# A change to a kernel

A Trainium2 kernel in raw Bass. Each change is traced through the code before it is run; then its result is given, and at the end why.

## The inputs

From the reference program:

~~~python
D_MODEL = 1024
BATCH = 1
SEQ = 256
DEPTH = 2
GRID_W = 64
CTX_LEN = 256
Q_BLOCK = 128
ROPE_THETA = 10000.0
EPS = 1e-6
N_MOD = 6
MLA_HEADS = 8
MLA_NOPE = 64
MLA_ROPE = 32
MLA_V = 64
MLA_Q_RANK = 384
MLA_KV_RANK = 256
POOL_WINDOWS = (2, 4, 8, 16)
POOL_WIDTH = 512
POOL_GROUP = POOL_WIDTH // len(POOL_WINDOWS)
MIX0_IN = MLA_Q_RANK + MLA_KV_RANK + MLA_ROPE + POOL_WIDTH
MIX0_OUT = MLA_HEADS * MLA_V + POOL_WIDTH
GQA_HEADS = 8
GQA_KV_HEADS = 2
GQA_HEAD_DIM = 128
GQA_GROUP = GQA_HEADS // GQA_KV_HEADS
GQA_Q_W = GQA_HEADS * GQA_HEAD_DIM
GQA_KV_W = GQA_KV_HEADS * GQA_HEAD_DIM
D_FF = 2816
CONV_W = 3
N_EVEN = (DEPTH + 1) // 2
N_ODD = DEPTH // 2
DEPTH_2 = 1
DA_HEADS = 8
DA_HEAD_DIM = 64
DA_V_DIM = 2 * DA_HEAD_DIM
DA_QK_W = DA_HEADS * 2 * DA_HEAD_DIM
DA_V_W = DA_HEADS * DA_V_DIM
DIL_PAIRS = ((128, 1), (512, 4), (2048, 16))
DIL_HEADS_PER_GROUP = 4
DIL_HEADS = DIL_HEADS_PER_GROUP * len(DIL_PAIRS)
DIL_HEAD_DIM = 64
DIL_W = DIL_HEADS * DIL_HEAD_DIM
def setup_inputs(seed=0):
    out = dict(first_inputs(seed))
    for name, value in second_inputs(seed + 1).items():
        if name != "x":
            out[name + "_2"] = value
    return out
def setup_inputs(seed=0):
    import zlib
    import numpy as np
    out = dict(_drawn_inputs(seed))
    spreads = {}
    factors = {'mla_g_q': 8.0,
     'mla_g_kv': 2.669,
     'gqa_g_q': 8.0,
     'gqa_g_k': 8.0,
     'ffn_conv_b': 3.477,
     'lambda_q1_2': 29.016,
     'lambda_k1_2': 56.424,
     'lambda_q2_2': 200.0,
     'lambda_k2_2': 3.51,
     'g_post_ffn2_2': 3.256}
    for name, (base, spread) in spreads.items():
        noise = np.random.default_rng([zlib.crc32(name.encode()), seed]).standard_normal(out[name].shape)
        drawn = base * np.exp(spread * noise) if base else spread * noise
        out[name] = __import__('jax').numpy.asarray(drawn.astype(out[name].dtype))
    for name, factor in factors.items():
        out[name] = (out[name] * factor).astype(out[name].dtype)
    return out
~~~

## The kernel

This version passes the check below. Parts that the changes do not touch are left out, as marked.

~~~python
from contextlib import ExitStack
import numpy as np
import concourse.bass as bass
from concourse import mybir
F32 = mybir.dt.float32
F32R = mybir.dt.float32r
I32 = mybir.dt.int32
ALU = mybir.AluOpType
ACT = mybir.ActivationFunctionType
AX = mybir.AxisListType
P = 128
D = 1024
KD = D // P
T = 256
TT = 2 * T
EPS = 1e-6
FF = 2816
NFF = FF // P
PAIRS = NFF // 2
STRIPE = 2048
RING = 3
MLA_H, NOPE, ROPE, MLA_QK = 8, 64, 32, 96
QR, KVR = 384, 256
MLA_SCALE = float(MLA_QK) ** -0.5
GQA_SCALE = 128.0 ** -0.5
B2_SCALE = 0.125
LAMBDA_INIT = 0.2
DIL_OUT = 4
WINDOWS = (2, 4, 8, 16)
PAD = 8
NEG = -1e30
def stripes():
    out, at = [], {}
    def add(stage, items):
        at[stage] = len(out)
        out.extend(items)
    def columns(name, layer, starts):
        return [(name, layer, "cols", c) for c in starts]
# ... lines 39 to 46 left out
    add("mix_in", columns("mix0_w_in", 0, (0, 256, 512, 672, 928)))
    add("mix_out", columns("mix0_w_out", 0, range(0, D, 256)))
    add("ffn0", ffn("ffn_w_up", "ffn_w_down", 0))
    add("gqa_in", columns("gqa_w_in", 0, range(0, 1536, 256)))
    add("gqa_out", columns("gqa_w_out", 0, range(0, D, 256)))
    add("ffn1", ffn("ffn_w_up", "ffn_w_down", 1))
    add("ffn2", ffn("w_gu1_2", "w_down1_2", 0))
# ... lines 54 to 62 stand in the diff
STRIPES, AT = stripes()
def need(eng, sem, value):
    if isinstance(value, int) and value <= 0:
        return
    eng.wait_ge(sem, value)
def build(nc, a, out):
    ctx = ExitStack()
    with ctx:
        def sem(name):
            return ctx.enter_context(nc.semaphore(name))
# ... lines 73 to 99 left out
        U2 = sb("U2", [P, 2112])
        a_hi = nc.alloc_sbuf_tensor_at("a_hi", [P, 2, TT], F32R, offset=u2_at)
        a_lo = nc.alloc_sbuf_tensor_at("a_lo", [P, 2, TT], F32R, offset=u2_at + 8 * TT)
        def view(at, *shape):
            n = int(np.prod(shape))
            v = U[:, at:at + n]
            names = "abcd"[:len(shape)]
            if len(shape) == 1:
                return v
            return v.rearrange(f"p ({' '.join(names)}) -> p {' '.join(names)}",
                               **{names[i]: shape[i] for i in range(1, len(shape))})
# ... lines 111 to 130 left out
        q_gqa = view(5632, 8, T)
        k_gqa = view(7680, 2, TT)
# ... lines 133 to 139 left out
        ka = view(5120, 8, T)
        yb = ka
        qd = view(3584, 6, T)
        kd = view(7168, 6, T)
        va = view(8704, 2, D)
        vd = view(10752, 2, 768)
# ... lines 146 to 152 stand in the diff
        row_max, row_neg, row_sum, row_inv = (
            small[:, 8 * i:8 * i + 8].rearrange("p (h r) -> p h r", h=2) for i in range(4))
        lam, g_sub = small[:, 32:40], small[:, 40:41]
        psum = ctx.enter_context(nc.psum_tensor("psum", [P, 8, TT], F32))
        def bank2(b):
            return psum[:, b, :].rearrange("p (s t) -> p s t", s=2)
        raw_in = [sem(f"raw_in{i}") for i in range(RING)]
        hi_made, lo_made = sem("hi_made"), sem("lo_made")
        stripe_started = sem("stripe_started")
        base_in, rows_in, par_in, small_in = (sem(n) for n in ("base_in", "rows_in", "par_in", "small_in"))
# ... lines 163 to 174 left out
        q_sums, k_sums, q_rot, q_copied, k_copied, q_roped = (
            sem(n) for n in ("q_sums", "k_sums", "q_rot", "q_copied", "k_copied", "q_roped"))
        at_s, at_mx, at_e, at_rs, at_pn, at_t, at_pt, at_o, at_hi, at_lo = (
            sem(n) for n in ("at_s", "at_mx", "at_e", "at_rs", "at_pn", "at_t", "at_pt", "at_o", "at_hi", "at_lo"))
        pool_pads, pool_seq, pool_d, pool_sums, pool_hi, pool_lo = (
            sem(n) for n in ("pool_pads", "pool_seq", "pool_d", "pool_sums", "pool_hi", "pool_lo"))
        o_sums, o_evac = sem("o_sums"), sem("o_evac")
        f_g, f_u, f_d, f_mid, f_left, f_conv, f_silu, f_prod, f_ahi, f_alo, f_x = (
            sem(n) for n in ("f_g", "f_u", "f_d", "f_mid", "f_left", "f_conv", "f_silu", "f_prod",
                             "f_ahi", "f_alo", "f_x"))
        gi_sums, gi_evac, gi_sq, gi_rot, gi_std, gi_fix = (
            sem(n) for n in ("gi_sums", "gi_evac", "gi_sq", "gi_rot", "gi_std", "gi_fix"))
        tb_seq, tb_ang, tb_sin = sem("tb_seq"), sem("tb_ang"), sem("tb_sin")
# ... lines 188 to 194 stand in the diff
                 (T, "post", 32, 0, 0), (T, "gain", 40, 0, 0), (T, "post", 48, 0, 0)]
        def chunks(n):
            return KD if NORMS[n][0] == TT else KD // 2
# ... lines 198 to 208 left out
        def block_cols(s):
            return slice(s * T, (s + 1) * T)
        def load(sp, i, src, n=0):
# ... lines 212 to 230 left out
        def ahead_hi(act, i, n=0):
            if not isinstance(n, int) or i + 2 + 3 * n < len(STRIPES):
                split_hi(act, i + 2, n)
        def ahead_lo(dve, i, n=0):
            if not isinstance(n, int) or i + 2 + 3 * n < len(STRIPES):
                split_lo(dve, i + 2, n)
        def begin_stripe(pe, i, n=0):
            pe.wait_ge(lo_made, i + 1 + 3 * n)
# ... lines 239 to 243 left out
        def product(pe, dst, i, col, acts, first, done=None, tiles=KD, pitch=256, ready=None):
            slot = i % RING
            for k in range(tiles):
                if ready is not None:
                    ready(k)
                c = k * pitch + col
                made = three(dst, (w_hi[:, slot, c:c + P], w_lo[:, slot, c:c + P]), acts(k),
                             k == 0, k == tiles - 1)
                if first and k == 0:
                    made[0].then_inc(stripe_started, 1)
            if done is not None:
                made[-1].then_inc(done, 1)
        def product_rows(pe, dst, i, acts, first, start, done=None):
# ... lines 257 to 264 left out
        def h_cols(lo, hi):
            return lambda k: (h_hi[:, k, lo:hi], h_lo[:, k, lo:hi])
# ... lines 267 to 305 left out
        def norm_vector(dve, n, src, factor=1.0):
# ... lines 307 to 427 left out
        def mix_in_scalar(act):
            for s in range(5):
# ... lines 430 to 444 left out
                if s == 1:
                    act.wait_ge(mi_ss, 3)
                    act.wait_ge(n_rinv, 1)
                    nc.scalar.activation(std[:, :], psum[:, 4, :], ACT.Sqrt, bias=eps,
                                         scale=1.0 / QR).then_inc(mi_std, 1)
                if s == 2:
                    act.wait_ge(mi_ss, 5)
                    nc.scalar.activation(scr[:, 0, :], psum[:, 5, :], ACT.Sqrt, bias=eps,
                                         scale=1.0 / KVR).then_inc(mi_std, 1)
# ... lines 454 to 490 left out
        def values_tensor(pe):
# ... lines 492 to 494 left out
            for t in range(4):
                for k in range(2):
# ... lines 497 to 503 stand in the diff
            need(pe, q_roped, 3 * h)
            for k in range(3):
# ... lines 506 to 511 stand in the diff
                                        start=k == 0, stop=k == 1)
            made.then_inc(k_sums, 1)
# ... lines 514 to 517 left out
        def q_copy_scalar(act, h):
            act.wait_ge(q_sums, h + 1)
            need(act, at_s, 3 * (h - 1))
            nc.scalar.activation(q_mla[0:MLA_QK, h % 2, :], psum[0:MLA_QK, 0, :], ACT.Copy).then_inc(q_copied, 1)
        def k_copy_vector(dve, h):
            dve.wait_ge(k_sums, h + 1)
            need(dve, at_s, 3 * (h - 1))
            nc.vector.tensor_copy(k_mla[0:NOPE, h % 2, :], psum[0:NOPE, 1, :]).then_inc(k_copied, 1)
        def q_rope_vector(dve, h):
# ... lines 527 to 531 left out
            nc.vector.tensor_tensor(q, q, tmp, ALU.add).then_inc(q_roped, 1)
        pt_l = pt_mla[:, 0:1024].rearrange("p (k q) -> p k q", k=4)
# ... lines 534 to 547 stand in the diff
        def at_base(cfg, per):
            return cfg["base"] * MLA["heads"] * per(MLA)
        def n_rows(cfg):
            return len(cfg["rows"])
        def n_banks(cfg):
            return len(cfg["score_banks"])
        def n_turns(cfg):
            return len(cfg["turns"])
        def mla_scores(pe, h, b):
# ... lines 557 to 559 left out
            for t in range(2):
                made = nc.tensor.matmul(psum[:, 4, t * T:(t + 1) * T], q[:, t * P:(t + 1) * P], k[:, 0:T],
# ... lines 562 to 571 stand in the diff
            done, turned = at_base(cfg, n_rows) + n_rows(cfg) * h, at_base(cfg, n_turns) + n_turns(cfg) * h
            banks = [b for b, *_ in cfg["turns"]]
            for g, (bank, pieces, _, rows) in enumerate(cfg["turns"]):
                pe.wait_ge(at_pn, done + rows)
                before = [x for x in range(g) if banks[x] == bank]
                last = max(x for x in range(len(banks)) if banks[x] == bank)
                need(pe, at_pt, turned + before[-1] + 1 if before else turned - n_turns(cfg) + last + 1)
                for slot, col, to in pieces:
                    made = nc.tensor.transpose(psum[:, bank, to:to + P], scr[:, 3 * (h % 2) + slot, col:col + P], ident)
                made.then_inc(at_t, 1)
# ... lines 582 to 592 left out
        def gqa_out_tensor(pe, h):
            pe.wait_ge(at_pt, at_base(GQA, n_turns) + 2 * (h + 1))
            need(pe, at_lo, 8 + h - 1)
            for t in range(4):
                made = nc.tensor.matmul(psum[:, 4 + h % 2, 0:T], v_gqa[:, t, P * (h // 4):P * (h // 4 + 1)],
                                        pt_g[:, t, :], start=t == 0, stop=t == 3)
            made.then_inc(at_o, 1)
        def exp_scalar(act, cfg, h):
            n = at_base(cfg, lambda c: n_banks(c) + 1) + (n_banks(cfg) + 1) * (h + 1)
# ... lines 602 to 607 stand in the diff
        def turned_scalar(act, cfg, h):
            turned = at_base(cfg, n_turns) + n_turns(cfg) * h
            need(act, at_o, 8 * cfg["base"] + h)
            for g, (bank, _, dst, _) in enumerate(cfg["turns"]):
                act.wait_ge(at_t, turned + g + 1)
                k = dst.shape[1]
                nc.scalar.activation(dst, psum[:, bank, :].rearrange("p (k q) -> p k q", k=k),
                                     ACT.Copy).then_inc(at_pt, 1)
# ... lines 616 to 620 left out
        def out_hi_scalar(act, cfg, h):
            act.wait_ge(at_o, 8 * cfg["base"] + h + 1)
            src, hi, _ = head_out(cfg, h)
            nc.scalar.activation(hi, src, ACT.Copy).then_inc(at_hi, 1)
        def out_lo_vector(dve, cfg, h):
            dve.wait_ge(at_hi, 8 * cfg["base"] + h + 1)
            src, hi, lo = head_out(cfg, h)
            nc.vector.tensor_tensor(lo, src, hi.bitcast(F32), ALU.subtract).then_inc(at_lo, 1)
        def max_vector(dve, cfg, h):
            scored = at_base(cfg, n_banks) + n_banks(cfg) * h
            n = at_base(cfg, lambda c: n_banks(c) + 1) + (n_banks(cfg) + 1) * h
# ... lines 632 to 638 stand in the diff
            nc.vector.tensor_scalar(row_neg[:, h % 2, 0:r], row_max[:, h % 2, 0:r], -cfg["scale"], None,
                                    ALU.mult).then_inc(at_mx, 1)
        def norm_rows_vector(dve, cfg, h):
            made = at_base(cfg, n_rows) + n_rows(cfg) * h
            R = n_rows(cfg)
            dve.wait_ge(at_e, made + R)
            nc.vector.reciprocal(row_inv[:, h % 2, 0:R], row_sum[:, h % 2, 0:R]).then_inc(at_rs, 1)
            dve.wait_ge(at_rs, 8 * cfg["base"] + h + 1)
            for r, (_, lo, cols, slot) in enumerate(cfg["rows"]):
# ... lines 648 to 676 stand in the diff
        def mla_vector(dve):
            k_copy_vector(dve, 0)
            q_rope_vector(dve, 0)
            for h in range(MLA_H):
                if h + 1 < MLA_H:
# ... lines 682 to 689 left out
        def pool_gpsimd(pool):
# ... lines 691 to 697 left out
            for g, w in enumerate(WINDOWS):
                pool.wait_ge(mi_evac, 7 + g)
                src, length, step = pool_p[:, g, :, :], T + 2 * PAD, 1
                while step < w:
# ... lines 702 to 705 left out
                    src, step = dst, 2 * step
# ... lines 707 to 721 left out
        def pool_scalar(act):
            for g in range(4):
                act.wait_ge(pool_sums, g + 1)
                nc.scalar.activation(h_hi[:, 4 + g, :], psum[:, g, :], ACT.Copy,
                                     scale=par[:, 1, 93 + g:94 + g]).then_inc(pool_hi, 1)
# ... lines 727 to 839 left out
        def ffn_tensor(pe, f):
            i0 = AT[f"ffn{f}"]
            G, U_, D_ = (ffn_stripe(f, w, False) for w in "gud")
# ... lines 843 to 898 left out
        def ffn_scalar(act, f):
            i0 = AT[f"ffn{f}"]
            G, U_, D_ = (ffn_stripe(f, w, False) for w in "gud")
# ... lines 902 to 956 left out
        def ffn_vector(dve, f):
            i0 = AT[f"ffn{f}"]
            wide = FFNS[f]["wide"]
            G, U_, D_ = (ffn_stripe(f, w, False) for w in "gud")
# ... lines 961 to 1049 left out
        def gqa_in_scalar(act):
# ... lines 1051 to 1056 left out
            for s in range(6):
# ... lines 1058 to 1060 left out
                for u in ((s,) if s < 4 else (2 * s - 4, 2 * s - 3)):
                    act.wait_ge(gi_sums, u + 1)
                    if u < 6:
# ... lines 1064 to 1066 left out
                        nc.scalar.activation(g_tmp[:, u % 2, :], psum[:, u % 4, :], ACT.Copy,
                                             scale=par[:, 1, 97:98] if u < 4 else par[:, 1, 98:99]).then_inc(gi_evac, 1)
# ... lines 1069 to 1073 left out
        def gqa_in_vector(dve):
# ... lines 1075 to 1098 left out
            for s in range(6):
                ahead_lo(dve, GI + s)
                if 1 <= s < 5:
                    rope(s - 1)
            rope(4)
            rope(5)
# ... lines 1105 to 1132 stand in the diff
        PI_TOP = 3.1415925
        def tables_vector(dve):
            seq = 0
# ... lines 1136 to 1140 left out
            ang, turns, red = scr[:, 3, 0:T], scr[:, 3, T:TT], scr[:, 4, :]
# ... lines 1142 to 1222 left out
        C_S, C_MX, C_E, C_RS, C_PN, C_T, C_PT, C_O = 56, 80, 80, 32, 80, 48, 48, 24
        DOWN, CLIP, OVERFLOW = 2.0 ** -20, 2.0 ** 78, 2.0 ** 88
        def diff_probs(h, c):
            return scr[:, 3 * (h % 2) + c, :].rearrange("p (q k) -> p q k", q=2)
        def diff_tensor(pe):
            pe.wait_ge(r_fix, 3 * N_ROT)
            pe.wait_ge(r_evac, 21)
            def turns(h):
                pe.wait_ge(at_pn, B_PN + 4 * (h + 1))
                need(pe, at_pt, B_PT + h)
                for q in range(2):
                    for k in range(2):
                        made = nc.tensor.transpose(psum[:, 4, k * T + q * P:k * T + (q + 1) * P],
                                                   diff_probs(h, 0)[:, q, k * P:(k + 1) * P], ident)
                made.then_inc(at_t, 1)
            def outputs(h):
                pe.wait_ge(at_pt, B_PT + h + 1)
                need(pe, d_copied, h - 1)
                for k in range(2):
# ... lines 1242 to 1264 stand in the diff
                act.wait_ge(at_o, B_O + h)
# ... lines 1266 to 1272 stand in the diff
                    for q in range(2):
# ... lines 1274 to 1282 stand in the diff
                                     scale=DOWN).then_inc(d_sq, 1)
            for p in range(4):
                act.wait_ge(d_ss, p + 1)
                need(act, d_rinv, 3 * p - 2)
# ... lines 1287 to 1293 stand in the diff
                                 ACT.Copy).then_inc(d_hi, 1)
        def diff_lo(dve, p):
            dve.wait_ge(d_hi, p + 1)
            nc.vector.tensor_tensor(h_lo[:, 2 * p:2 * p + 2, 0:T],
                                    scr[:, p % 3, :].rearrange("p (s t) -> p s t", s=2),
                                    h_hi[:, 2 * p:2 * p + 2, 0:T].bitcast(F32), ALU.subtract).then_inc(d_lo, 1)
        def diff_vector(dve):
            for h in range(8):
                par_ = h % 2
                for c in range(2):
                    dve.wait_ge(at_s, B_S + 2 * h + c + 1)
                    nc.vector.tensor_reduce(row_max[:, par_, 2 * c:2 * c + 2], bank2(2 * par_ + c), AX.X,
                                            ALU.max).then_inc(at_mx, 1)
# ... lines 1307 to 1312 stand in the diff
                nc.vector.tensor_scalar(row_inv[:, par_, 2:4], row_inv[:, par_, 2:4], lam[:, 5:6], None,
                                        ALU.mult).then_inc(at_rs, 1)
                dve.wait_ge(at_rs, B_RS + 2 * h + 2)
                p0, p1 = diff_probs(h, 0), diff_probs(h, 1)
                for q in range(2):
                    nc.vector.tensor_scalar(p1[:, q, :], p1[:, q, :], row_inv[:, par_, 2 + q:3 + q], None,
                                            ALU.mult).then_inc(at_pn, 1)
                for q in range(2):
                    dve.wait_ge(at_pn, B_PN + 4 * h + q + 1)
                    nc.vector.scalar_tensor_tensor(out=p0[:, q, :], in0=p0[:, q, :], scalar=row_inv[:, par_, q:q + 1],
                                                   in1=p1[:, q, :], op0=ALU.mult, op1=ALU.subtract).then_inc(at_pn, 1)
            for p in range(4):
                dve.wait_ge(d_copied, 8)
                need(dve, d_ss, p - 2)
                nc.vector.tensor_scalar(scr[:, 3 + p % 3, :].rearrange("p (s t) -> p s t", s=2),
                                        qa[:, 2 * p:2 * p + 2, :], CLIP, -CLIP, ALU.min,
                                        ALU.max).then_inc(d_clip, 1)
            for p in range(4):
                dve.wait_ge(d_std, p + 1)
                if p >= 3:
                    dve.wait_ge(d_lo, p - 2)
# ... lines 1334 to 1340 left out
                nc.vector.scalar_tensor_tensor(out=scr[:, p % 3, :], in0=qa[:, 2 * p:2 * p + 2, :].rearrange("p s t -> p (s t)"),
                                               scalar=g_sub, in1=rinv[:, :], op0=ALU.mult,
                                               op1=ALU.mult).then_inc(d_t, 1)
# ... lines 1344 to 1349 stand in the diff
                need(pe, at_pt, C_PT + 3 * j)
                for g in range(3):
                    for q in range(2):
                        for k in range(2):
                            made = nc.tensor.transpose(psum[:, 3 + g, k * T + q * P:k * T + (q + 1) * P],
                                                       scr[:, 3 * (j % 2) + g, q * T + k * P:q * T + (k + 1) * P], ident)
                    made.then_inc(at_t, 1)
            def outputs(j):
                pe.wait_ge(at_pt, C_PT + 3 * (j + 1))
                r = slice(64 * (j % 2), 64 * (j % 2) + 64)
# ... lines 1360 to 1384 stand in the diff
                need(act, at_o, C_O + j)
# ... lines 1386 to 1412 stand in the diff
                if j == 1:
                    dve.wait_ge(d_ss, 4)
                need(dve, at_t, C_T + 3 * (j - 1))
                for g in range(3):
                    dve.wait_ge(at_s, C_S + 3 * j + g + 1)
                    nc.vector.tensor_tensor(scr[:, 3 * par_ + g, :].rearrange("p (q k) -> p q k", q=2), bank2(g),
                                            masks[g], ALU.add).then_inc(at_mx, 1)
                dve.wait_ge(at_mx, C_MX + 5 * j + 3)
                for q in range(2):
                    made = nc.vector.tensor_reduce(row_max[:, par_, q:q + 1],
                                                   scr[:, 3 * par_:3 * par_ + 3, block_cols(q)], AX.XY, ALU.max)
                made.then_inc(at_mx, 1)
# ... lines 1425 to 1482 stand in the diff
            nc.scalar.activation(h_hi[:, 2 * s:2 * s + 2, 0:T], yb[:, 2 * s:2 * s + 2, :], ACT.Copy).then_inc(p_hi, 1)
        def merged_lo(dve, s):
            dve.wait_ge(p_hi, s + 1)
# ... lines 1486 to 1505 stand in the diff
                    merged_lo(dve, s - 1)
            merged_lo(dve, 3)
# ... lines 1508 to 1510 left out
        def _(sp):
            sp.dma_start(const[:, 0:5 * P + 1], a["const_base"]).then_inc(base_in, 16)
            rows = par_rows
# ... lines 1514 to 1751 left out
    base = np.zeros((P, 5 * P + 1), f)
# ... lines 1753 to 1755 left out
    for which, rows in ((0, range(NOPE, MLA_QK, 2)), (1, range(0, P, 2))):
# ... lines 1757 to 1781 left out
    apart = [np.where((i[:P] - j) % d == 0, 0, NEG)[:, None] for d in (4, 16)]
# ... lines 1783 to 1811 left out
~~~

## The check

Each version is built for the chip and then run in the instruction-level simulator with its race detector on. The run must end, and the outputs must be finite and agree with the reference within bounds. A version can fail by a data race, a semaphore race, a deadlock, NaN or inf, wrong values, a read of memory that it has not written, or a refusal by the build. The simulator fills memory that was never written with NaN and refuses most reads of bytes that still belong to an earlier tile.

## Change 1, to the kernel above

~~~diff
--- before.py
+++ after.py
@@ -54,9 +54,13 @@
     qk = [*range(0, 2048, 256), *range(3072, 3840, 256), *range(3840, 4608, 256)]
     v = [*range(2048, 3072, 256), *range(4608, 5376, 256)]
     add("qkv", columns("w_in_2", 0, qk + v))
-    add("proj", [x for s in range(4) for x in
-                 (("w_proj_a_2", 0, "cols", 256 * s), ("w_in_2", 0, "cols", 5376 + 256 * s))]
-        + [("w_proj_b_2", 0, "rows", 0)] + columns("w_in_2", 0, range(6400, 7424, 256)))
+    gate_b = columns("w_in_2", 0, range(6400, 7424, 256))
+    add("gate_a", columns("w_in_2", 0, range(5376, 6400, 256)))
+    add("gate_b01", gate_b[:2])
+    add("proj_a", columns("w_proj_a_2", 0, range(0, D, 256)))
+    add("gate_b2", gate_b[2:3])
+    add("proj_b", [("w_proj_b_2", 0, "rows", 0)])
+    add("gate_b3", gate_b[3:])
     add("w_out", columns("w_out_2", 0, range(0, D, 256)))
     add("ffn3", ffn("w_gu2_2", "w_down2_2", 0))
     return out, at
@@ -146,7 +150,8 @@
         tab_b2 = view(12288, 2, T)
         dil_mask = view(12800, 4, T)
         pos_i = view(13824, T)
-        sgate = view(0, 2, TT)
+        gate_a = [view(12288, TT), view(13824, TT), U2[:, TT:2 * TT], U2[:, 3 * TT:4 * TT]]
+        gate_b = view(8704, 4, TT)
         out_rows = view(8704, 2, D)
         par_rows = std[:, :].rearrange("p (n c) -> p n c", c=P)
         lam_rows = view(14080, 4, 64)
@@ -188,7 +193,9 @@
         r_sums, r_evac, r_rot, r_fix = (sem(n) for n in ("r_sums", "r_evac", "r_rot", "r_fix"))
         d_clip, d_copied, d_sq, d_ss, d_std, d_t, d_rinv, d_hi, d_lo = (
             sem(n) for n in ("d_clip", "d_copied", "d_sq", "d_ss", "d_std", "d_t", "d_rinv", "d_hi", "d_lo"))
-        p_sums, p_sig, p_m, p_hi, p_lo = (sem(n) for n in ("p_sums", "p_sig", "p_m", "p_hi", "p_lo"))
+        ga_sums, ga_kept, ga_sig, gb_sums, gb_sig, pa_sums, pb_sums, p_m, p_hi, p_lo = (
+            sem(n) for n in ("ga_sums", "ga_kept", "ga_sig", "gb_sums", "gb_sig", "pa_sums", "pb_sums", "p_m", "p_hi",
+                             "p_lo"))
         y_turned, y_rows, stored = sem("y_turned"), sem("y_rows"), sem("stored")
         NORMS = [(TT, "mod", 0, 1, 0), (TT, "mod", 0, 4, 3), (TT, "mod", 1, 1, 0), (T, "mod", 1, 4, 3),
                  (T, "final", 0, 0, 0), (T, "gain", 8, 0, 0), (T, "post", 16, 0, 0), (T, "gain", 24, 0, 0),
@@ -497,7 +504,7 @@
                     made = nc.tensor.matmul(psum[:, t, :], ckv[:, k, t * P:(t + 1) * P], w_uv[:, k, :],
                                             start=k == 0, stop=k == 1)
                 made.then_inc(v_sums, 1)
-        def qk_tensor(pe, h):
+        def q_tensor(pe, h):
             if h == 0:
                 pe.wait_ge(v_evac, 4)
                 pe.wait_ge(mi_fix, 12)
@@ -506,6 +513,7 @@
                 made = nc.tensor.matmul(psum[0:MLA_QK, 0, :], w_uq[:, k, MLA_QK * h:MLA_QK * (h + 1)], cq[:, k, :],
                                         start=k == 0, stop=k == 2)
             made.then_inc(q_sums, 1)
+        def k_tensor(pe, h):
             need(pe, k_copied, h)
             for k in range(2):
                 made = nc.tensor.matmul(psum[0:NOPE, 1, :], w_uk[:, k, NOPE * h:NOPE * (h + 1)], ckv[:, k, :],
@@ -534,14 +542,14 @@
         pt_c = pt_mla[:, 1024:1536].rearrange("p (k q) -> p k q", k=2)
         pt_g = pt_gqa.rearrange("p (k q) -> p k q", k=4)
         MLA = dict(
-            heads=8, scale=MLA_SCALE, base=0, score_banks=((2, 1), (3, 1), (4, 2)),
+            heads=8, scale=MLA_SCALE, base=0, apart=0, score_banks=((2, 1), (3, 1), (4, 2)),
             rows=((2, 0, 512, 0), (3, 0, 512, 1), (4, 0, 256, 2), (4, 256, 256, 2)),
             turns=((5, [(0, 128 * k, 128 * k) for k in range(4)], pt_l[:, :, 0:P], 1),
                    (6, [(1, 128 * k, 128 * k) for k in range(4)], pt_l[:, :, P:T], 2),
-                   (5, [(2, 256 * q + 128 * k, 256 * k + 128 * q) for q in range(2) for k in range(2)],
+                   (1, [(2, 256 * q + 128 * k, 256 * k + 128 * q) for q in range(2) for k in range(2)],
                     pt_c[:, :, :], 4)))
         GQA = dict(
-            heads=8, scale=GQA_SCALE, base=1, score_banks=((0, 1), (1, 1)),
+            heads=8, scale=GQA_SCALE, base=1, apart=6, score_banks=((0, 1), (1, 1)),
             rows=((0, 0, 512, 0), (1, 0, 512, 1)),
             turns=((2, [(0, 128 * k, 128 * k) for k in range(4)], pt_g[:, :, 0:P], 1),
                    (3, [(1, 128 * k, 128 * k) for k in range(4)], pt_g[:, :, P:T], 2)))
@@ -562,10 +570,11 @@
                                         start=True, stop=True)
             return made
         def gqa_scores(pe, h, b):
-            return nc.tensor.matmul(psum[:, b, :], q_gqa[:, h, b * P:(b + 1) * P], k_gqa[:, h // 4, :],
+            return nc.tensor.matmul(psum[:, b + 6 * (h % 2), :], q_gqa[:, h, b * P:(b + 1) * P], k_gqa[:, h // 4, :],
                                     start=True, stop=True)
         def scores_tensor(pe, cfg, h, scores):
-            need(pe, at_e, at_base(cfg, n_rows) + n_rows(cfg) * h)
+            before = h - 1 if cfg["apart"] else h
+            need(pe, at_e, at_base(cfg, n_rows) + n_rows(cfg) * before if before > 0 or cfg["base"] else 0)
             for b in range(n_banks(cfg)):
                 scores(pe, h, b).then_inc(at_s, 1)
         def turns_tensor(pe, cfg, h):
@@ -602,6 +611,7 @@
             act.wait_ge(at_mx, n)
             need(act, at_t, at_base(cfg, n_turns) + n_turns(cfg) * (h - 1))
             for r, (bank, lo, cols, slot) in enumerate(cfg["rows"]):
+                bank += cfg["apart"] * (h % 2)
                 nc.scalar.activation(scr[:, 3 * (h % 2) + slot, lo:lo + cols], psum[:, bank, lo:lo + cols], ACT.Exp,
                                      bias=row_neg[:, h % 2, r:r + 1], scale=cfg["scale"],
                                      accum_out=row_sum[:, h % 2, r:r + 1]).then_inc(at_e, 1)
@@ -632,7 +642,7 @@
             r = 0
             for b, (bank, blocks_) in enumerate(cfg["score_banks"]):
                 dve.wait_ge(at_s, scored + b + 1)
-                src = psum[:, bank, :].rearrange("p (r k) -> p r k", r=blocks_)
+                src = psum[:, bank + cfg["apart"] * (h % 2), :].rearrange("p (r k) -> p r k", r=blocks_)
                 nc.vector.tensor_reduce(row_max[:, h % 2, r:r + blocks_], src, AX.X, ALU.max).then_inc(at_mx, 1)
                 r += blocks_
             dve.wait_ge(at_mx, n + n_banks(cfg))
@@ -648,29 +658,39 @@
                 p = scr[:, 3 * (h % 2) + slot, lo:lo + cols]
                 nc.vector.tensor_scalar(p, p, row_inv[:, h % 2, r:r + 1], None, ALU.mult).then_inc(at_pn, 1)
         def mla_tensor(pe):
-            qk_tensor(pe, 0)
+            def turns(h):
+                pe.wait_ge(k_copied, min(h + 3, MLA_H))
+                turns_tensor(pe, MLA, h)
+            q_tensor(pe, 0)
+            k_tensor(pe, 0)
             q_rotate_tensor(pe, 0)
+            q_tensor(pe, 1)
             for h in range(MLA_H):
                 if h + 1 < MLA_H:
-                    qk_tensor(pe, h + 1)
+                    k_tensor(pe, h + 1)
                 pe.wait_ge(q_roped, 3 * (h + 1))
                 pe.wait_ge(k_copied, h + 1)
                 scores_tensor(pe, MLA, h, mla_scores)
                 if h + 1 < MLA_H:
                     q_rotate_tensor(pe, h + 1)
                 if h:
-                    turns_tensor(pe, MLA, h - 1)
+                    turns(h - 1)
+                if h + 2 < MLA_H:
+                    q_tensor(pe, h + 2)
+                if h:
                     mla_out_tensor(pe, h - 1)
-            turns_tensor(pe, MLA, MLA_H - 1)
+            turns(MLA_H - 1)
             mla_out_tensor(pe, MLA_H - 1)
         def mla_scalar(act):
             q_copy_scalar(act, 0)
+            q_copy_scalar(act, 1)
             for h in range(MLA_H):
-                if h + 1 < MLA_H:
-                    q_copy_scalar(act, h + 1)
                 exp_scalar(act, MLA, h)
                 if h:
                     turned_scalar(act, MLA, h - 1)
+                if h + 2 < MLA_H:
+                    q_copy_scalar(act, h + 2)
+                if h:
                     out_hi_scalar(act, MLA, h - 1)
             turned_scalar(act, MLA, MLA_H - 1)
             out_hi_scalar(act, MLA, MLA_H - 1)
@@ -1105,28 +1125,28 @@
         def gqa_tensor(pe):
             pe.wait_ge(gi_fix, 30)
             pe.wait_ge(gi_evac, 8)
+            scores_tensor(pe, GQA, 0, gqa_scores)
+            scores_tensor(pe, GQA, 1, gqa_scores)
             for h in range(8):
-                scores_tensor(pe, GQA, h, gqa_scores)
-                if h:
-                    turns_tensor(pe, GQA, h - 1)
-                    gqa_out_tensor(pe, h - 1)
-            turns_tensor(pe, GQA, 7)
-            gqa_out_tensor(pe, 7)
+                turns_tensor(pe, GQA, h)
+                if h + 2 < 8:
+                    scores_tensor(pe, GQA, h + 2, gqa_scores)
+                gqa_out_tensor(pe, h)
         def gqa_scalar(act):
+            exp_scalar(act, GQA, 0)
             for h in range(8):
-                exp_scalar(act, GQA, h)
-                if h:
-                    turned_scalar(act, GQA, h - 1)
-                    out_hi_scalar(act, GQA, h - 1)
-            turned_scalar(act, GQA, 7)
-            out_hi_scalar(act, GQA, 7)
+                if h + 1 < 8:
+                    exp_scalar(act, GQA, h + 1)
+                turned_scalar(act, GQA, h)
+                out_hi_scalar(act, GQA, h)
         def gqa_vector(dve):
+            max_vector(dve, GQA, 0)
+            norm_rows_vector(dve, GQA, 0)
             for h in range(8):
-                max_vector(dve, GQA, h)
-                norm_rows_vector(dve, GQA, h)
-                if h:
-                    out_lo_vector(dve, GQA, h - 1)
-            out_lo_vector(dve, GQA, 7)
+                if h + 1 < 8:
+                    max_vector(dve, GQA, h + 1)
+                    norm_rows_vector(dve, GQA, h + 1)
+                out_lo_vector(dve, GQA, h)
         TWO_PI = 6.283185307179586
         PI_1, PI_2, PI_3 = 6.28125, 0.0019350051879882812, 3.0199159819e-07
         ROUND = 12582912.0
@@ -1242,23 +1262,44 @@
                     made = nc.tensor.matmul(psum[:, 5 + h % 2, 0:T], va[:, k, h * P:(h + 1) * P],
                                             pt_b2[:, k * T:(k + 1) * T], start=k == 0, stop=k == 1)
                 made.then_inc(at_o, 1)
-            for h in range(8):
+            def scores(h):
                 need(pe, at_e, B_E + 4 * (h - 1))
-                for c in range(2):
-                    r = slice(64 * c, 64 * (c + 1))
-                    for q in range(2):
+                for q in range(2):
+                    for c in range(2):
+                        r = slice(64 * c, 64 * (c + 1))
                         made = nc.tensor.matmul(psum[:, 2 * (h % 2) + c, block_cols(q)],
                                                 qa[r, h, q * P:(q + 1) * P], ka[r, h, :], start=True, stop=True)
-                    made.then_inc(at_s, 1)
-                if h:
-                    turns(h - 1)
-                    outputs(h - 1)
-            turns(7)
-            outputs(7)
+                        if q:
+                            made.then_inc(at_s, 1)
+            scores(0)
+            scores(1)
+            for h in range(8):
+                turns(h)
+                if h + 2 < 8:
+                    scores(h + 2)
+                gate_a_tensor(pe, h)
+                outputs(h)
+            dil_scores(pe, 0)
             for p in range(4):
                 pe.wait_ge(d_sq, p + 1)
+                if p == 3:
+                    pe.wait_ge(ga_kept, 4)
                 nc.tensor.matmul(psum[:, 4 + p, :], ones, scr[:, 3 + p % 3, :], start=True,
                                  stop=True).then_inc(d_ss, 1)
+            gate_tensor(pe, GB01, 3, gb_sums)
+            pe.wait_ge(d_t, 1)
+            gate_tensor(pe, GB01 + 1, 4, gb_sums)
+        GA, GB01, PA, GB2, PB, GB3 = (AT[n] for n in ("gate_a", "gate_b01", "proj_a", "gate_b2", "proj_b", "gate_b3"))
+        def gate_tensor(pe, i, bank, done, acts=(T, TT)):
+            begin_stripe(pe, i)
+            for t in range(2):
+                product(pe, psum[:, bank, block_cols(t)], i, t * P, h_cols(*acts), t == 0, done if t else None)
+        def gate_a_tensor(pe, h):
+            s, t = divmod(h, 2)
+            if t == 0:
+                begin_stripe(pe, GA + s)
+                need(pe, ga_kept, s)
+            product(pe, psum[:, 7, block_cols(t)], GA + s, t * P, h_cols(T, TT), t == 0, ga_sums if t else None)
         def diff_scalar(act):
             def finish(h):
                 act.wait_ge(at_t, B_T + h + 1)
@@ -1266,7 +1307,7 @@
                 nc.scalar.activation(pt_b2[:, 0:TT], psum[:, 4, :], ACT.Copy).then_inc(at_pt, 1)
                 act.wait_ge(at_o, B_O + h + 1)
                 nc.scalar.activation(qa[:, h, :], psum[:, 5 + h % 2, 0:T], ACT.Copy).then_inc(d_copied, 1)
-            for h in range(8):
+            def exponentials(h):
                 act.wait_ge(at_mx, B_MX + 3 * (h + 1))
                 need(act, at_t, B_T + h - 1)
                 for c in range(2):
@@ -1274,9 +1315,17 @@
                         nc.scalar.activation(diff_probs(h, c)[:, q, :], psum[:, 2 * (h % 2) + c, block_cols(q)],
                                              ACT.Exp, bias=row_neg[:, h % 2, 2 * c + q:2 * c + q + 1], scale=B2_SCALE,
                                              accum_out=row_sum[:, h % 2, 2 * c + q:2 * c + q + 1]).then_inc(at_e, 1)
-                if h:
-                    finish(h - 1)
-            finish(7)
+            exponentials(0)
+            for h in range(8):
+                if h + 1 < 8:
+                    exponentials(h + 1)
+                finish(h)
+                s = h // 2
+                if h % 2 == 0:
+                    ahead_hi(act, GA + s)
+                else:
+                    act.wait_ge(ga_sums, s + 1)
+                    nc.scalar.activation(gate_a[s], psum[:, 7, :], ACT.Copy).then_inc(ga_kept, 1)
             for p in range(4):
                 act.wait_ge(d_clip, p + 1)
                 nc.scalar.activation(scr[:, 3 + p % 3, :], scr[:, 3 + p % 3, :], ACT.Square,
@@ -1287,7 +1336,15 @@
                 nc.scalar.activation(std[:, :], psum[:, 4 + p, :], ACT.Sqrt, bias=eps_down, scale=1.0 / P).then_inc(d_std, 1)
                 if p:
                     diff_hi(act, p - 1)
+            ahead_hi(act, GB01)
             diff_hi(act, 3)
+            act.wait_ge(ga_kept, 4)
+            for s in range(4):
+                nc.scalar.activation(gate_a[s], gate_a[s], ACT.Sigmoid).then_inc(ga_sig, 1)
+            for s in range(2):
+                act.wait_ge(gb_sums, s + 1)
+                nc.scalar.activation(gate_b[:, s, :], psum[:, 3 + s, :], ACT.Sigmoid).then_inc(gb_sig, 1)
+            ahead_hi(act, GB01 + 1)
         def diff_hi(act, p):
             act.wait_ge(d_t, p + 1)
             nc.scalar.activation(h_hi[:, 2 * p:2 * p + 2, 0:T], scr[:, p % 3, :].rearrange("p (s t) -> p s t", s=2),
@@ -1307,6 +1364,8 @@
                 dve.wait_ge(at_mx, B_MX + 3 * h + 2)
                 nc.vector.tensor_scalar(row_neg[:, par_, :], row_max[:, par_, :], -B2_SCALE, None,
                                         ALU.mult).then_inc(at_mx, 1)
+                if h % 2 == 0:
+                    ahead_lo(dve, GA + h // 2)
                 dve.wait_ge(at_e, B_E + 4 * (h + 1))
                 nc.vector.reciprocal(row_inv[:, par_, :], row_sum[:, par_, :]).then_inc(at_rs, 1)
                 dve.wait_ge(at_rs, B_RS + 2 * h + 1)
@@ -1344,6 +1403,16 @@
                 if p:
                     diff_lo(dve, p - 1)
             diff_lo(dve, 3)
+            ahead_lo(dve, GB01)
+        def dil_scores(pe, j):
+            need(pe, at_mx, C_MX + 5 * (j - 1) + 3) if j else None
+            for g in range(3):
+                hd = 4 * g + j
+                r = slice(64 * (hd % 2), 64 * (hd % 2) + 64)
+                for q in range(2):
+                    made = nc.tensor.matmul(psum[:, g, block_cols(q)], qd[r, hd // 2, q * P:(q + 1) * P],
+                                            kd[r, hd // 2, :], start=True, stop=True)
+                made.then_inc(at_s, 1)
         def dil_tensor(pe):
             def turns(j):
                 pe.wait_ge(at_pn, C_PN + 2 * (j + 1))
@@ -1360,25 +1429,22 @@
                 for g in range(3):
                     for k in range(2):
                         c = 64 * (4 * g + j)
-                        made = nc.tensor.matmul(psum[r, 6 + j // 2, 0:T], vd[:, k, c:c + 64],
+                        made = nc.tensor.matmul(psum[r, 6, block_cols(j // 2)], vd[:, k, c:c + 64],
                                                 pt_b2[:, g * TT + k * T:g * TT + (k + 1) * T],
                                                 start=g == k == 0, stop=g == 2 and k == 1)
                 made.then_inc(at_o, 1)
             for j in range(DIL_OUT):
-                need(pe, at_mx, C_MX + 5 * (j - 1) + 3)
                 if j == 0:
-                    pe.wait_ge(d_t, 4)
-                for g in range(3):
-                    hd = 4 * g + j
-                    r = slice(64 * (hd % 2), 64 * (hd % 2) + 64)
-                    for q in range(2):
-                        made = nc.tensor.matmul(psum[:, g, block_cols(q)], qd[r, hd // 2, q * P:(q + 1) * P],
-                                                kd[r, hd // 2, :], start=True, stop=True)
-                    made.then_inc(at_s, 1)
-                if j:
-                    turns(j - 1)
+                    pe.wait_ge(d_lo, 4)
+                need(pe, p_m, j)
+                gate_tensor(pe, PA + j, 7, pa_sums, (0, T))
+                if j == 0:
+                    pe.wait_ge(gb_sig, 2)
+                else:
                     outputs(j - 1)
-            turns(DIL_OUT - 1)
+                if j + 1 < DIL_OUT:
+                    dil_scores(pe, j + 1)
+                turns(j)
             outputs(DIL_OUT - 1)
         def dil_scalar(act):
             def finish(j):
@@ -1386,27 +1452,25 @@
                 for g in range(3):
                     act.wait_ge(at_t, C_T + 3 * j + g + 1)
                     nc.scalar.activation(pt_b2[:, g * TT:(g + 1) * TT], psum[:, 3 + g, :], ACT.Copy).then_inc(at_pt, 1)
-                if j % 2:
-                    act.wait_ge(at_o, C_O + j + 1)
-                    p = j // 2
-                    nc.scalar.activation(a_hi[:, 0, block_cols(p)], psum[:, 6 + p, 0:T], ACT.Copy).then_inc(d_hi, 1)
-            for j in range(DIL_OUT):
+                if j == DIL_OUT - 1:
+                    act.wait_ge(at_o, C_O + DIL_OUT)
+                    nc.scalar.activation(a_hi[:, 0, :], psum[:, 6, :], ACT.Copy).then_inc(d_hi, 1)
+            def exponentials(j):
                 act.wait_ge(at_mx, C_MX + 5 * (j + 1))
                 for q in range(2):
                     rows = scr[:, 3 * (j % 2):3 * (j % 2) + 3, block_cols(q)]
                     nc.scalar.activation(rows, rows, ACT.Exp, bias=row_neg[:, j % 2, q:q + 1], scale=B2_SCALE,
                                          accum_out=row_sum[:, j % 2, q:q + 1]).then_inc(at_e, 1)
-                if j:
-                    finish(j - 1)
-            finish(DIL_OUT - 1)
+            exponentials(0)
+            for j in range(DIL_OUT):
+                if j + 1 < DIL_OUT:
+                    exponentials(j + 1)
+                ahead_hi(act, PA + j)
+                finish(j)
         def dil_vector(dve):
-            def lo(p):
-                dve.wait_ge(d_hi, 4 + p + 1)
-                nc.vector.tensor_tensor(a_lo[:, 0, block_cols(p)], psum[:, 6 + p, 0:T],
-                                        a_hi[:, 0, block_cols(p)].bitcast(F32), ALU.subtract).then_inc(d_lo, 1)
             dve.wait_ge(tab_in, 32)
             masks = (dil_mask[:, 0:2, :], double(dil_mask[:, 2, :]), double(dil_mask[:, 3, :]))
-            for j in range(DIL_OUT):
+            def maxima(j):
                 par_ = j % 2
                 if j == 0:
                     dve.wait_ge(d_lo, 4)
@@ -1425,58 +1489,46 @@
                 dve.wait_ge(at_mx, C_MX + 5 * j + 4)
                 nc.vector.tensor_scalar(row_neg[:, par_, 0:2], row_max[:, par_, 0:2], -B2_SCALE, None,
                                         ALU.mult).then_inc(at_mx, 1)
+            maxima(0)
+            ahead_lo(dve, GB01 + 1)
+            for j in range(DIL_OUT):
+                par_ = j % 2
                 dve.wait_ge(at_e, C_E + 2 * (j + 1))
                 nc.vector.reciprocal(row_inv[:, par_, 0:2], row_sum[:, par_, 0:2]).then_inc(at_rs, 1)
                 dve.wait_ge(at_rs, C_RS + j + 1)
                 for q in range(2):
                     rows = scr[:, 3 * par_:3 * par_ + 3, block_cols(q)]
                     nc.vector.tensor_scalar(rows, rows, row_inv[:, par_, q:q + 1], None, ALU.mult).then_inc(at_pn, 1)
-                if j == 2:
-                    lo(0)
-            lo(1)
-        PJ = AT["proj"]
+                if j + 1 < DIL_OUT:
+                    maxima(j + 1)
+                dve.wait_ge(ga_sig, j + 1)
+                dve.wait_ge(pa_sums, j + 1)
+                nc.vector.tensor_tensor(yb[:, 2 * j:2 * j + 2, :], gate_a[j].rearrange("p (s t) -> p s t", s=2),
+                                        bank2(7), ALU.mult).then_inc(p_m, 1)
+                ahead_lo(dve, PA + j)
+            dve.wait_ge(d_hi, 5)
+            nc.vector.tensor_tensor(a_lo[:, 0, :], psum[:, 6, :], a_hi[:, 0, :].bitcast(F32),
+                                    ALU.subtract).then_inc(d_lo, 1)
         def proj_tensor(pe):
-            pe.wait_ge(d_lo, 4)
-            for s in range(4):
-                for which in range(2):
-                    i, bank = PJ + 2 * s + which, 2 * (s % 2) + which
-                    begin_stripe(pe, i)
-                    if which == 0:
-                        need(pe, p_m, s - 1)
-                        if s == 0:
-                            pe.wait_ge(at_mx, C_MX + 5 * DIL_OUT)
-                    acts = h_cols(T, TT) if which else h_cols(0, T)
-                    for t in range(2):
-                        product(pe, psum[:, bank, block_cols(t)], i, t * P, acts, t == 0, p_sums if t else None)
-            begin_stripe(pe, PJ + 8)
-            pe.wait_ge(d_lo, 6)
-            pe.wait_ge(at_pt, C_PT + 3 * DIL_OUT)
+            pe.wait_ge(at_mx, C_MX + 5 * DIL_OUT)
+            gate_tensor(pe, GB2, 0, gb_sums)
+            begin_stripe(pe, PB)
+            pe.wait_ge(d_lo, 5)
             for m in range(KD):
-                product(pe, psum[:, 4 + m // 2, block_cols(m % 2)], PJ + 8, m * P,
+                product(pe, psum[:, 2 + m // 2, block_cols(m % 2)], PB, m * P,
                         lambda k: (a_hi[:, 0, block_cols(k)], a_lo[:, 0, block_cols(k)]), m == 0,
-                        p_sums if m == KD - 1 else None, tiles=2, pitch=D)
-            for s in range(4):
-                begin_stripe(pe, PJ + 9 + s)
-                need(pe, p_m, 4 if s == 0 else 0)
-                need(pe, p_sig, 4 + s - 1)
-                for t in range(2):
-                    product(pe, psum[:, 2 + s % 2, block_cols(t)], PJ + 9 + s, t * P, h_cols(T, TT), t == 0,
-                            p_sums if t else None)
+                        pb_sums if m == KD - 1 else None, tiles=2, pitch=D)
+            gate_tensor(pe, GB3, 1, gb_sums)
         def proj_scalar(act):
-            for s in range(4):
-                ahead_hi(act, PJ + 2 * s)
-                ahead_hi(act, PJ + 2 * s + 1)
-                act.wait_ge(p_sums, 2 * s + 2)
-                need(act, p_m, s - 1)
-                nc.scalar.activation(sgate[:, s % 2, :], psum[:, 2 * (s % 2) + 1, :], ACT.Sigmoid).then_inc(p_sig, 1)
-            ahead_hi(act, PJ + 8)
-            for s in range(4):
-                ahead_hi(act, PJ + 9 + s)
-                act.wait_ge(p_sums, 9 + s + 1)
-                need(act, p_m, 4 + 2 * (s - 1) if s else 3)
-                nc.scalar.activation(sgate[:, s % 2, :], psum[:, 2 + s % 2, :], ACT.Sigmoid).then_inc(p_sig, 1)
-                if s:
-                    merged_hi(act, s - 1)
+            for s, i in ((2, GB2), (3, GB3)):
+                ahead_hi(act, i)
+                if s == 2:
+                    ahead_hi(act, PB)
+                act.wait_ge(gb_sums, s + 1)
+                nc.scalar.activation(gate_b[:, s, :], psum[:, s - 2, :], ACT.Sigmoid).then_inc(gb_sig, 1)
+                if s == 2:
+                    for m in range(3):
+                        merged_hi(act, m)
             merged_hi(act, 3)
         def merged_hi(act, s):
             act.wait_ge(p_m, 4 + 2 * (s + 1))
@@ -1486,20 +1538,16 @@
             nc.vector.tensor_tensor(h_lo[:, 2 * s:2 * s + 2, 0:T], yb[:, 2 * s:2 * s + 2, :],
                                     h_hi[:, 2 * s:2 * s + 2, 0:T].bitcast(F32), ALU.subtract).then_inc(p_lo, 1)
         def proj_vector(dve):
+            ahead_lo(dve, GB2)
+            ahead_lo(dve, PB)
+            dve.wait_ge(pb_sums, 1)
             for s in range(4):
-                ahead_lo(dve, PJ + 2 * s)
-                ahead_lo(dve, PJ + 2 * s + 1)
-                dve.wait_ge(p_sig, s + 1)
-                nc.vector.tensor_tensor(yb[:, 2 * s:2 * s + 2, :], sgate[:, s % 2, :].rearrange("p (s t) -> p s t", s=2),
-                                        bank2(2 * (s % 2)), ALU.mult).then_inc(p_m, 1)
-            ahead_lo(dve, PJ + 8)
-            for s in range(4):
-                ahead_lo(dve, PJ + 9 + s)
-                dve.wait_ge(p_sig, 4 + s + 1)
-                dve.wait_ge(p_m, 4 + 2 * s)
-                g = sgate[:, s % 2, :].rearrange("p (s t) -> p s t", s=2)
+                if s == 3:
+                    ahead_lo(dve, GB3)
+                dve.wait_ge(gb_sig, s + 1)
+                g = gate_b[:, s, :].rearrange("p (s t) -> p s t", s=2)
                 y = yb[:, 2 * s:2 * s + 2, :]
-                nc.vector.tensor_tensor(g, g, bank2(4 + s), ALU.mult).then_inc(p_m, 1)
+                nc.vector.tensor_tensor(g, g, bank2(2 + s), ALU.mult).then_inc(p_m, 1)
                 dve.wait_ge(p_m, 4 + 2 * s + 1)
                 nc.vector.tensor_tensor(y, y, g, ALU.add).then_inc(p_m, 1)
                 if s:
~~~

### Trace

1. Hunks in order.
- Stripe list: "proj" splits into gate_a(4), gate_b01(2), proj_a(4), gate_b2, proj_b, gate_b3; still 13 stripes, reordered.
- Views: `sgate` goes; `gate_a` (two U regions, two U2 regions) and `gate_b` view(8704, 4, TT) come.
- Semaphores: `p_sums, p_sig` become ga_*, gb_*, pa_sums, pb_sums.
- `qk_tensor` splits into `q_tensor` and `k_tensor`.
- MLA third turn moves from bank 5 to bank 1; GQA gains `apart=6`, so odd heads score in banks 6 and 7.
- `scores_tensor`, `exp_scalar` and `max_vector` follow `apart`.
- MLA and GQA loops are pipelined one head deeper.
- `diff_tensor`: scores two heads ahead, `gate_a_tensor` in bank 7, then dil_scores(0), two gate_b products in banks 3 and 4.
- `diff_scalar`: `exponentials`, `finish`, `ahead_hi(act, GA + s)`, gate copies and sigmoids.
- `diff_vector`: `ahead_lo(dve, GA + h // 2)` on even heads, before the wait on `at_e`.
- Dil: `proj_a` product PA+j in bank 7, outputs gathered in bank 6, one hi and one lo split.
- Proj: only GB2, PB and GB3 remain.

2. Stripe numbering. Tensor order is GA..GA+3, GB01, GB01+1, PA..PA+3, GB2, PB, GB3. That equals the list order. Both ahead sequences visit each index once in the same order. `ahead_hi(i)` splits i+2, and `begin_stripe` waits for `lo_made` i+1. Numbering agrees.

3. MLA bank 1. In iteration h=1 the tensor queue runs k_tensor(2), scores(1), rotate(2), then turns(0), which waits `k_copied` >= min(3, 8) = 3. Does k_copy(2) come without that turn? It needs k_sums 3 and at_s 3, both produced earlier. Its exact place in `mla_vector` is left out. For g=2, bank 1 gives an empty `before` and last=2, so the at_pt bound is `turned`: previous head's third turn copied. k_tensor(3) in iteration h=2 rewrites bank 1 after mla_out_tensor(0); the wait on at_pt in that function is among the left-out lines. At h=7 min(9, 8) = 8 is reachable. No printed line shows a fault.

4. MLA q side. q_copy(2) on the scalar queue follows exp(0) and needs at_s 3, which scores(0) gives. It writes q_mla slot 0, whose last reader was scores(0). The tensor queue reaches scores(0) without it. Order is sound.

5. GQA. For h=0, `before` is -1 and the bound is 32 - 2 = 30, already met. For h=1 it is 32, all MLA rows. For h=2, it is 34, head 0's exponentials, which free banks 0 and 1. Head 7 writes banks 6 and 7 after 32 + 12 = 44, head 5's rows. The scalar loop does exp(1) before turned(0); exp(1) needs head 1's maxima, and the vector loop does max(1) after norm(0), whose inputs come from exp(0). This chain moves.

6. Diff, first trip, by queue. The tensor queue issues scores(0) and scores(1), then turns(0), with `pe.wait_ge(at_pn, B_PN + 4 * (h + 1))`, that is B_PN+4. Only afterwards come scores(2) and `gate_a_tensor(pe, 0)`, whose first matmul raises `stripe_started` for GA.
The scalar queue runs exponentials(0), which needs B_MX+3, then exponentials(1), with `act.wait_ge(at_mx, B_MX + 3 * (h + 1))` = B_MX+6, then finish(0), which needs at_t B_T+1, and only then `ahead_hi(act, GA + s)` with s=0, which splits stripe GA+2.

7. The vector queue on h=0: two maxima raise at_mx to B_MX+2, row_neg raises it to B_MX+3, then `if h % 2 == 0: ahead_lo(dve, GA + h // 2)`, that is split_lo for GA+2. Can the lo part of GA+2 be formed here? The body of `split_lo` is left out. The two-part weights `w_hi`, `w_lo` and semaphores `hi_made`, `lo_made`, like the printed activation splits (`wait_ge(d_hi, p + 1)` followed by value minus hi), mean that it takes raw minus hi and so needs the hi part of GA+2.
Has an earlier phase made it? The last qkv stripe is GA-1, and its ahead call reaches GA+1; calling ahead for GA is what supplies GA+2, and that call now sits in the scalar loop after finish(0).

8. The cycle then follows. Vector waits in ahead_lo(GA) for the hi part of GA+2. Scalar cannot produce it before exponentials(1), which needs B_MX+6, while at_mx stands at B_MX+3; the missing three increments belong to vector's head 1, later on the blocked queue. Moreover finish(0) needs turns(0), which needs B_PN+4, and the four `at_pn` increments of head 0 are also behind ahead_lo(GA). The vector loop body was not pipelined: its waits on at_e and its row norms for h=0 stand right after the new call. The engines' queues are in order, so nothing steps past the wait.

9. Might the slot reuse alone free it? GA+2 uses the slot of GA-1 in a ring of three. One safe signal that GA-1 is finished is the start of GA, raised in `gate_a_tensor(pe, 0)`, itself after turns(0) and B_PN+4. So a guard on `stripe_started` would close the same ring through the tensor queue. A `split_lo` with neither wait would be racy, which contradicts the passing base.

10. Remaining places. gate_a_tensor writes bank 7, outputs use 5 and 6, turns use 4, scores use 0 to 3: disjoint. d_ss for p=3 rewrites bank 7 after `pe.wait_ge(ga_kept, 4)`. GB01 in bank 3 follows all head exponentials; GB01+1 in bank 4 waits `d_t` 1, after the bank 4 Sqrt. In dil, vector calls ahead_lo(PA+j) after p_m; scalar calls ahead_hi(PA+j) after exponentials(j+1), whose maxima(j+1) precede on vector. That phase has no such ring, so the misplacement is confined to diff.

11. PSUM sharing in dil: outputs for j/2 = 0 and 1 occupy disjoint columns of bank 6. Odd j uses partitions 64 to 127, a different quadrant pair. By the Trainium skill's PSUM page, a starting matmul clears bits and not data over the bank's quadrants; the finished first half keeps its values. `p_m` j guards bank 7 before the next PA product. No fault found.

12. Weighing. The ring at diff head 0 exists on every schedule and involves ordinary waits on all three queues. Its one unseen element is the hi-before-lo wait in `split_lo`, which the split itself demands. Nothing earlier in MLA or GQA shows a printed fault. The forecast is a hang in the differential attention phase, with vector held in ahead_lo(GA), scalar in exponentials(1) and tensor in turns(0).

Verdict before the run: it deadlocks (chance of passing: 7 in 100).

### Result

The version deadlocked.

~~~text
DeadlockException: Deadlock detected!
simulate(): machine quiescent with 17 timeline(s) still parked — deadlock:
  core 0 I-10097: parked on SemWait { wait: SyncWait { sync_type: semaphore, id: 103, ant_name: Some("hi_made"), wait_mode: sem_ge_imm, wait_value: Some(142), wait_reg: None }, receive_overhead_ns: 7 }
  core 0 I-10575: parked on SemWait { wait: SyncWait { sync_type: semaphore, id: 96, ant_name: Some("barrier_Pool_Activation_PE_DVE_SP_gather"), wait_mode: sem_ge_imm, wait_value: Some(4), wait_reg: None }, receive_overhead_ns: 8 }
  core 0 I-306: parked on SemWait { wait: SyncWait { sync_type: semaphore, id: 104, ant_name: Some("lo_made"), wait_mode: sem_ge_imm, wait_value: Some(142), wait_reg: None }, receive_overhead_ns: 0 }
[cut]
~~~

## Trying a fix

Steps 7 and 8 found this: `hi_made` 142 is the high half of stripe 141, GA+2 (139 stripes likely precede GA). The `lo_made` 142 wait likely belongs to the load of stripe 144. The cut hides the rest. Repair: call `ahead_lo` after head h+1's maxima and norms.

~~~diff
--- before.py
+++ after.py
@@ -1365,6 +1365,4 @@
                 nc.vector.tensor_scalar(row_neg[:, par_, :], row_max[:, par_, :], -B2_SCALE, None,
                                         ALU.mult).then_inc(at_mx, 1)
-                if h % 2 == 0:
-                    ahead_lo(dve, GA + h // 2)
                 dve.wait_ge(at_e, B_E + 4 * (h + 1))
                 nc.vector.reciprocal(row_inv[:, par_, :], row_sum[:, par_, :]).then_inc(at_rs, 1)
@@ -1381,4 +1379,6 @@
                     nc.vector.scalar_tensor_tensor(out=p0[:, q, :], in0=p0[:, q, :], scalar=row_inv[:, par_, q:q + 1],
                                                    in1=p1[:, q, :], op0=ALU.mult, op1=ALU.subtract).then_inc(at_pn, 1)
+                if h % 2:
+                    ahead_lo(dve, GA + h // 2)
             for p in range(4):
                 dve.wait_ge(d_copied, 8)
~~~

At the end of head 1, vector has supplied all that `exponentials(1)`, `turns(0)` and `finish(0)` await, so `ahead_hi(act, GA)` arrives. Heads 3, 5 and 7 repeat the pattern, and each low half is ready two heads before its `begin_stripe`. Four calls remain, in order. The later phases have never run, and a race or reused view there, partly in left-out lines, is the main risk. Chance of passing: 77 in 100.

The patched version passed the check.

The pass confirms that moving the call cures the cycle; the patched version was not run on a chip. "each low half is ready two heads before its `begin_stripe`" fails for head 7: it splits GB01+1, begun after the head loop with no further head between. The call gives up its place ahead of the wait on `at_e`; by the printed waits, on odd heads the place after `row_neg` would keep it (not run). The stripe count and the load's wait rest on left-out lines.

## Why change 1 failed

The deciding rule is in the Trainium skill's PSUM page: VectorE and ScalarE queues are strict FIFO, so no later maximum or row norm passes a blocked wait. Before the change no stripe was split inside the differential head loop. The "proj" loops called `ahead_hi` and `ahead_lo` at the head of matching iterations, and every printed wait for `p_m` that the scalar queue had to pass before a hi call was for vector work queued ahead of the matching lo call. A chip would hang too, since the order of the queued instructions is the same (not run).

The trace in hindsight. The forecast was right. Steps 7 and 8 decided it and hold. Step 7 rested on the left-out body of `split_lo` and inferred its need for the hi part; the parked `hi_made` wait settles that. Step 9 guessed at a further guard on `stripe_started`, which the message does not show. Step 3 left the place of k_copy(2) and the waits of mla_out_tensor unseen, and the patched version keeps those lines and passed. Step 10's finding that the dil phase has no such ring also fits that pass.

To carry over. When work is reordered on one engine's queue, for example by pipelining its loop a head ahead, check each call that waits across engines: whatever the producer needs from the waiting queue before it can signal, directly or through a third engine, must be issued ahead of that call on the waiting queue.
